# A change to a kernel

A Trainium2 kernel in Tile. Each change is traced through the code before it is run; then its result is given, and at the end why.

## The inputs

From the reference program:

~~~python
D_MODEL = 1024
BATCH = 1
SEQ = 1024
DEPTH = 1
D_MIX = D_MODEL
RET_WIDTH = D_MIX // 2
RET_HEADS = 4
RET_HEAD_DIM = RET_WIDTH // RET_HEADS
RET_CHUNK = 128
ROPE_BASE = 10000.0
SSM_WIDTH = D_MIX - RET_WIDTH
SSM_GROUP = 16
SSM_GROUPS = SSM_WIDTH // SSM_GROUP
SSM_STATE = 64
DT_MIN = 1e-3
DT_MAX = 1e-1
D_FF = 4 * D_MODEL
NORM_EPS = 1e-6
IN_COLS = 4 * RET_WIDTH + SSM_WIDTH
_first_inputs = first_inputs
CTX_LEN = 256
GRID_W = 64
D_SSM = D_MODEL
SSM_HEADDIM = 64
SSM_HEADS = D_SSM // SSM_HEADDIM
SSM_GROUPS_2 = 2
D_STATE = 128
D_CONV = 5
CHUNK = 128
D_POOL = D_MODEL
POOL_WINDOWS = (2, 4, 8, 16)
POOL_GROUP = D_POOL // len(POOL_WINDOWS)
D_MIX_2 = D_SSM + D_POOL
D_XBC = D_SSM + 2 * SSM_GROUPS_2 * D_STATE
D_IN_PROJ = D_SSM + D_XBC + 2 * SSM_HEADS + D_POOL
D_FF_2 = 4 * D_MODEL
EPS = 1e-6
IN_SPLITS = (D_SSM, D_SSM + D_XBC, D_SSM + D_XBC + 2 * SSM_HEADS)
_first_inputs_2 = second_inputs
_narrow_inputs = second_inputs
_drawn_inputs = setup_inputs
def setup_inputs(seed=0):
    out = dict(first_inputs(seed))
    for name, value in second_inputs(seed + 1).items():
        if name != "x":
            out[name + "_2"] = value
    return out
def setup_inputs(seed=0):
    import zlib
    import numpy as np
    out = dict(_drawn_inputs(seed))
    spreads = {}
    factors = {}
    for name, (base, spread) in spreads.items():
        noise = np.random.default_rng([zlib.crc32(name.encode()), seed]).standard_normal(out[name].shape)
        drawn = base * np.exp(spread * noise) if base else spread * noise
        out[name] = __import__('jax').numpy.asarray(drawn.astype(out[name].dtype))
    for name, factor in factors.items():
        out[name] = (out[name] * factor).astype(out[name].dtype)
    return out
~~~

## The kernel

This version passes the check below. Parts that the changes do not touch are left out, as marked.

~~~python
import math
from contextlib import ExitStack
import concourse.bass as bass
# ... lines 4 to 9 stand in the diff
ALU = mybir.AluOpType
MULT, ADD, SUB = ALU.mult, ALU.add, ALU.subtract
P = 128
MAGIC = float(1.5 * 2**23)
EPS = 1e-6
# ... lines 15 to 18 left out
WINDOWS = (2, 4, 8, 16)
def flat(ap):
    return ap.rearrange("p a b -> p (a b)")
class Pipe:
    def __init__(self, makers, period):
        self.makers, self.period, self.tick, self.active = list(makers), period, 0, []
    def step(self):
        if self.makers and self.tick % self.period == 0:
            self.active.append(self.makers.pop(0)())
        self.tick += 1
        self.active = [g for g in self.active if next(g, self) is not self]
    def busy(self):
        return bool(self.active or self.makers)
class Kern:
    def __init__(self, tc, ctx, A, out, dbg=None):
        self.tc, self.nc, self.A, self.out, self.dbg = tc, tc.nc, A, out, dbg or {}
# ... lines 35 to 37 left out
        self.cst = e(tc.tile_pool(name="cst", bufs=1))
        self.wp = e(tc.tile_pool(name="wp", bufs=1))
        self.ap = e(tc.tile_pool(name="act", bufs=1))
        self.dr = e(tc.tile_pool(name="dr", bufs=1, space=bass.MemoryType.DRAM))
        self.psp = e(tc.tile_pool(name="ps", bufs=1, space=bass.MemoryType.PSUM))
        nc = self.nc
        self.ident = self.const("ident", [P, P])
        self.mhalf = self.cst.tile([P, 16], F32, name="mhalf")
        nc.vector.memset(self.mhalf, -0.5)
        self.x1 = self.dr.tile([8, P, 1024], F32, name="x1d")
        self.x2 = self.dr.tile([8, P, 1024], F32, name="x2d")
        self.x3 = self.dr.tile([8, P, 1024], F32, name="x3d")
        self.hc_d = self.dr.tile([P, 8, 256], F32, name="hc_d")
        self.ada_d = self.dr.tile([8, 1024], F32, name="ada_d")
    def const(self, name, shape, pool=None):
        t = (pool or self.cst).tile(shape, F32, name="c_" + name)
        self.nc.sync.dma_start(t, self.A[name])
        return t
# ... lines 56 to 58 left out
    def row(self, src, n, pool, tag=None, bufs=1):
        t = pool.tile([P, n], F32, tag=tag or "row", name="row", bufs=bufs)
        self.nc.sync.dma_start(t, src.to_broadcast([P, n]))
        return t
    def small(self, n=1):
        return self.cst.tile([P, 16], F32, tag="small", name="small", bufs=12)[:, 0:n]
    def ps(self, tag="mm"):
        bufs = {"mm": 3, "tr": 2, "aux": 3}[tag]
        return self.psp.tile([P, 512], F32, tag=tag, name="ps_" + tag, bufs=bufs)
    def wunit(self, src):
        nc = self.nc
        raw = self.wp.tile([P, 1024], F32, tag="raw", name="raw", bufs=2)
        nc.sync.dma_start(raw, src)
        hi = self.wp.tile([P, 1024], F32R, tag="whi", name="whi", bufs=5)
        lo = self.wp.tile([P, 1024], F32R, tag="wlo", name="wlo", bufs=5)
        nc.scalar.copy(hi, raw)
        nc.vector.tensor_tensor(lo, raw, hi.bitcast(F32), SUB)
        return hi, lo
    def actT(self):
        return (self.ap.tile([P, 8, 512], F32R, tag="ah", name="ah", bufs=2),
                self.ap.tile([P, 8, 512], F32R, tag="al", name="al", bufs=2))
    def mm3(self, ps, ah, al, bh, bl, first, last):
        mm = self.nc.tensor.matmul
        mm(ps, ah, bh, start=first, stop=False)
        mm(ps, ah, bl, start=False, stop=False)
        mm(ps, al, bh, start=False, stop=last)
    def split(self, hi, lo, src):
        self.nc.scalar.copy(hi, src)
        self.nc.vector.tensor_tensor(lo, src, hi.bitcast(F32), SUB)
    def rstd(self, ss, n, out=None):
        c = ss.shape[1]
        ms = self.small(c)
        self.nc.vector.tensor_scalar(ms, ss, 1.0 / n, EPS, MULT, ADD)
        r = self.small(c) if out is None else out
        self.nc.gpsimd.tensor_tensor(r, ms, self.mhalf[:, 0:c], ALU.pow)
        return r
    def sumsq(self, src, junk):
        ss = self.small(1)
        self.nc.scalar.activation(junk, src, AF.Square, accum_out=ss)
        return ss
    def transposes(self, src, dst_hi, dst_lo, tok, k0=0, nk=8):
        nc = self.nc
        for q in range(nk // 4):
            ps = self.ps("tr").rearrange("p (a b) -> p a b", b=P)
            for j in range(4):
                c = (4 * q + j) * P
                nc.tensor.transpose(ps[:, j], src[:, c:c + P], self.ident)
            ks = slice(k0 + 4 * q, k0 + 4 * q + 4)
            self.split(dst_hi[:, ks, tok], dst_lo[:, ks, tok], ps)
    def norm_T(self, src, pool, a_row, sh_row, xT, t):
        nc = self.nc
        h = pool.tile([P, 1024], F32, tag="p4", name="nh", bufs=3)
        r = self.rstd(self.sumsq(src, h), 1024)
        nc.vector.scalar_tensor_tensor(h, src, r, a_row, MULT, MULT)
        if sh_row is not None:
            (nc.vector if t % 2 else nc.gpsimd).tensor_tensor(h, h, sh_row, ADD)
        hi, lo = xT
        self.transposes(h, hi, lo, slice(t * P, t * P + P))
    def mark(self, first):
        bb = self.nc.cur_bb.bb.instructions
        want = {E.DVE, E.Activation} if first else {E.PE}
        todo = set(want)
        for i in reversed(bb):
            if i.engine in todo:
                self.anchor[i.engine] = i.name
                todo.discard(i.engine)
                if not todo:
                    break
    def side(self, step):
        n0 = len(self.nc.cur_bb.bb.instructions)
        step()
        for i in self.nc.cur_bb.bb.instructions[n0:]:
            a = self.anchor.get(i.engine)
            if a is not None:
                self.tc.add_manual_dep(i, a, mybir.DependencyInfo(mybir.DependencyClass.NoSync,
                                                                  mybir.DependencyReason.DATA), reason="side")
    def stationary(self, unit, xT, ps, c0=0, nk=8, n=512, kk0=0):
        wh, wl = unit
        xh, xl = xT
        for kt in range(nk):
            c = slice(c0 + kt * P, c0 + kt * P + P)
            self.mm3(ps[:, 0:n], wh[:, c], wl[:, c], xh[:, kk0 + kt, 0:n], xl[:, kk0 + kt, 0:n],
                     kt == 0, kt == nk - 1)
    def moving(self, src, xTs, evac):
        units = [self.wunit(src[i]) for i in range(4)]
        for t in range(8):
            self.mark(True)
            xh, xl = xTs[t // 4]
            tok = slice((t % 4) * P, (t % 4) * P + P)
            ps = self.ps("mm")
            for kt in range(8):
                wh, wl = units[kt // 2]
                c = slice((kt % 2) * 512, (kt % 2) * 512 + 512)
                self.mm3(ps, xh[:, kt, tok], xl[:, kt, tok], wh[:, c], wl[:, c], kt == 0, kt == 7)
# ... lines 153 to 167 stand in the diff
                hh = pool.tile([P, 512], F32R, tag="hh", name="hh", bufs=4)
# ... lines 169 to 180 stand in the diff
                    for i in range(2):
                        self.mm3(ps, hid[i][0][:, ts], hid[i][1][:, ts], ws[i][0][:, ns], ws[i][1][:, ns],
                                 i == 0, i == 1)
                    a = acc[t][:, ns]
                    if b == 0:
# ... lines 186 to 193 stand in the diff
            h0 = ff1(u1, 0)
            if pend:
                ff2(b - 1, 1, *pend)
            if side is not None:
                next(side, None)
            if b < nb - 1:
                h1 = ff1(u1, 1)
            u2 = [self.wunit(w2[2 * b + i]) for i in range(2)]
            ff2(b, 0, h0, u2)
            if b == nb - 1:
                h1 = ff1(u1, 1)
            if side is not None:
# ... lines 206 to 211 stand in the diff
        n = x.shape[1]
        def T(nm, dt=F32):
            return pool.tile([P, n], dt, tag=tag, name="pe_" + nm, bufs=bufs)
        xc, k, r, q = T("xc"), T("k"), T("r"), T("q")
# ... lines 216 to 230 left out
        if minus1 is not None:
# ... lines 232 to 234 left out
        n, bufs = b.shape[1], NP2
# ... lines 236 to 261 left out
    def cmul(self, eng, outr, outi, ar, ai, br, bi, t):
        eng.tensor_tensor(outr, ar, br, MULT)
        eng.tensor_tensor(t, ai, bi, MULT)
        eng.tensor_tensor(outr, outr, t, SUB)
        eng.tensor_tensor(outi, ar, bi, MULT)
        eng.tensor_tensor(t, ai, br, MULT)
        eng.tensor_tensor(outi, outi, t, ADD)
    def prenorm1(self, xTs):
        with self.tc.tile_pool(name="p0", bufs=1, reuse_waits="tile") as p0:
            g = None
            for t in range(8):
                x = p0.tile([P, 1024], F32, tag="x", name="x", bufs=4)
                self.nc.sync.dma_start(x, self.A["x"][t])
                if g is None:
                    g = self.row(self.A["norm_mix_pre"], 1024, p0)
                self.norm_T(x, p0, g, None, xTs[t // 4], t % 4)
    def s5_params(self, p):
        nc, v = self.nc, self.nc.vector
        A = self.A
# ... lines 281 to 286 left out
        sgn = self.const("sgn", [P, 1], p)
# ... lines 288 to 298 left out
        self.psincos(p, flat(ang), sn, cs, cm1)
# ... lines 300 to 344 left out
        v.tensor_scalar(flat(lrs), flat(pw), sgn, None, MULT)
        v.tensor_scalar(flat(lin), flat(pi), -1.0, None, MULT)
        sns = T("sns", 256).rearrange("p (m g) -> p m g", g=32)
        v.tensor_scalar(flat(sns), flat(sn), sgn, None, MULT)
        tabs = []
        for nm, n, first in (("j", 16, 1), ("i", 8, 5)):
# ... lines 351 to 356 left out
            while m < n:
# ... lines 358 to 364 left out
    def s5_part(self, p, e, U_d, Y_d):
        nc, v, g = self.nc, self.nc.vector, self.nc.gpsimd
        A, s5 = self.A, self.s5
# ... lines 368 to 378 left out
        def combine(out, x, y, tr, ti, n):
            sh = [P, 4, n, 16]
            bx, by = (z.unsqueeze(2).to_broadcast(sh) for z in (x, y))
# ... lines 382 to 388 left out
        CL = p.tile([P, 4, 9, 16], F32, tag="p4", name="s5cl", bufs=4)
# ... lines 390 to 394 left out
        ps = quads("tr")
# ... lines 396 to 399 left out
        ps = quads("aux")
# ... lines 401 to 422 left out
        ps = quads("aux")
# ... lines 424 to 451 left out
        ps = quads("aux")
# ... lines 453 to 460 left out
    def retention_chunk(self, p, n, q, k, v, st, yr, sg_d):
# ... lines 462 to 465 left out
        for src, dst in ((k, kT), (q, qT)):
            ps = b3(self.ps("tr"))
            for h in range(NH):
                nc.tensor.transpose(ps[:, h], src[:, h], self.ident)
            nc.scalar.copy(dst, ps)
        sg = T("sg")
        nc.sync.dma_start(flat(sg), sg_d[n])
        yield
        ps = b3(self.ps("aux"))
# ... lines 475 to 491 left out
        yield
# ... lines 493 to 527 left out
    def block1_mix(self, xTs, mixTs):
        nc, d, g = self.nc, self.nc.vector, self.nc.gpsimd
        A = self.A
# ... lines 531 to 533 left out
        with self.tc.tile_pool(name="pa", bufs=1, reuse_waits="tile") as p:
            self.triu = self.const("triu", [P, P], p)
            units = [self.wunit(A["w_u"][ct]) for ct in range(4)]
            uTs = [p.tile([P, 8, P], F32, tag="p4", name="uT", bufs=4) for ct in range(4)]
            ud = U_d.rearrange("(s c) g n -> s c g n", c=16)
            for h in range(2):
                for ct in range(4):
                    ps = self.ps("mm")
                    self.stationary(units[ct], xTs[h], ps)
# ... lines 543 to 548 left out
            st = dict(cos=self.const("cos", [P, 8, 64], p), sin=self.const("sin", [P, 8, 64], p),
                      gC=self.const("gC", [P, NH], p), xi=self.const("xi", [P, NH], p),
                      xi2=self.const("xi2", [P, NH], p), vs=self.const("vs", [P, NH], p),
                      gain=self.row(A["ret_gn_gain"], 512, p).rearrange("p (h c) -> p h c", h=NH), R=None)
            self.s5_params(p)
            self.s5_d = self.const("s5_d", [P, 32], p)
            s5 = Pipe([lambda e=e: self.s5_part(p, e, U_d, Y_d) for e in range(8)], 3)
            ret = Pipe([], 1)
            vt, kt, yr = {}, {}, {}
            def step():
                ret.step()
                s5.step()
# ... lines 561 to 564 left out
            def ek(t, ps):
                kt[t] = self.rope(p, ps, t, st)
            def eq(t, ps):
                q = self.rope(p, ps, t, st)
                ret.makers.append(lambda: self.retention_chunk(p, t, q, kt.pop(t), vt.pop(t), st, yr, sg_d))
# ... lines 570 to 573 left out
            for src, evac in (("w_gate", eg), ("w_v", ev), ("w_k", ek), ("w_q", eq)):
                for _ in self.moving(A[src], xTs, evac):
                    self.side(step)
            while s5.busy() or ret.busy():
                self.side(step)
            mixTs += [self.actT(), self.actT()]
            for t in range(8):
                hi, lo = mixTs[t // 4]
                self.transposes(flat(yr[t]), hi, lo, slice((t % 4) * P, (t % 4) * P + P), 0, 4)
            yT = [[], []]
            yd = Y_d.rearrange("(t c) g n -> c t g n", c=16)
            for ct in range(4):
                raw = p.tile([P, 8, P], F32, tag="p4", name="yraw", bufs=4)
                for gl in range(8):
                    nc.sync.dma_start(raw[gl * 16:gl * 16 + 16], yd[:, :, ct * 8 + gl])
                for h in range(2):
                    hi = p.tile([P, 512], F32R, tag="p2", bufs=NP2, name="yhi")
                    lo = p.tile([P, 512], F32R, tag="p2", bufs=NP2, name="ylo")
                    src = raw[:, :, 64 * h:64 * h + 64]
                    v8 = lambda z: z.rearrange("p (n t) -> p t n", t=8)
                    nc.scalar.copy(v8(hi), src)
                    d.tensor_tensor(v8(lo), src, v8(hi).bitcast(F32), SUB)
                    yT[h].append((hi, lo))
            units = [self.wunit(A["w_glu"][ct]) for ct in range(4)]
            for h in range(2):
                for ct, (wh, wl) in enumerate(units):
                    pa, pb = self.ps("mm"), self.ps("mm")
                    for ps, o in ((pb, 4), (pa, 0)):
                        for kt_ in range(4):
                            c = slice((o + kt_) * P, (o + kt_) * P + P)
                            self.mm3(ps, wh[:, c], wl[:, c], yT[h][kt_][0], yT[h][kt_][1], kt_ == 0, kt_ == 3)
                    sg = p.tile([P, 512], F32, tag="p2", bufs=NP2, name="glu")
                    nc.scalar.activation(sg, pb, AF.Sigmoid)
# ... lines 607 to 613 stand in the diff
            def f(t, ps):
                if n == 0:
# ... lines 616 to 642 stand in the diff
        cols = []
        for nm in ("c_col", "cc_col"):
            raw = self.const(nm, [P, 8])
            c = self.cst.tile([P, 8], F32, name="s" + nm)
# ... lines 647 to 668 stand in the diff
                nc.sync.dma_start(b, A["b_ada"][:, jn * 512:jn * 512 + 512])
                v.tensor_tensor(b, ps[0:1], b, ADD)
                if j in gains:
                    g = p.tile([P, 512], F32, tag="r", name="ag", bufs=2)[0:1]
                    nc.sync.dma_start(g, A[gains[j]][:, ns])
                    if j in (1, 4):
                        v.scalar_tensor_tensor(b, b, 1.0, g, ADD, MULT)
# ... lines 676 to 688 stand in the diff
            yield
            for q in range(2):
                ps = self.ps("tr").rearrange("p (a b) -> p a b", b=P)
                for i in range(4):
# ... lines 693 to 697 left out
            yield
    def conv_stage(self, pc, xTs):
        nc, d, g = self.nc, self.nc.vector, self.nc.gpsimd
        A = self.A
        self.xs_d = self.dr.tile([10, P, 1024], F32, name="xs_d")
# ... lines 703 to 708 stand in the diff
            for q in range(2):
                raw = p.tile([P, 4, 256], F32, tag="hcr", name="hcr", bufs=2)
                nc.sync.dma_start(raw, self.hc_d[:, 4 * q:4 * q + 4])
                self.split(hc[0][:, 4 * q:4 * q + 4], hc[1][:, 4 * q:4 * q + 4], raw)
            W = 1286
            post = Pipe([], 1)
            for group in ((12, 8, 9), (0, 1, 2), (3, 4, 5), (6, 7, 10), (11,)):
                units, xps = {}, {}
                for u in group:
                    units[u] = self.wunit(A["w_xbc"][u])
                    xps[u] = xp = p.tile([P, W], F32, tag="xp", name="xp", bufs=4)
                    for c in (0, 258, 1284):
                        g.memset(xp[:, c:c + 2], 0.0)
                    if u in (10, 11):
                        g.memset(xp[:, 2:258], 0.0)
                for xT, n, c0 in ((xTs[0], 512, 260), (hc, 256, 2), (xTs[1], 512, 772)):
                    for u in group:
                        if n == 256 and u in (10, 11):
                            continue
                        self.mark(True)
                        ps = self.ps("mm")
                        self.stationary(units[u], xT, ps, n=n)
                        self.mark(False)
                        nc.scalar.copy(xps[u][:, c0:c0 + n], ps[:, 0:n])
                        if c0 == 772:
                            post.makers.append(lambda u=u, xp=xps[u]: self.conv_unit(pc, p, u, xp, cw, cb))
                        self.side(post.step)
            while post.busy():
                self.side(post.step)
    def conv_unit(self, pc, p, u, xp, cw, cb):
        nc, d = self.nc, self.nc.vector
        if u == 12:
            yield from self.dt_stage(pc, p, xp)
            return
        y = p.tile([P, 1286], F32, tag="cy", name="cy", bufs=3)[:, 0:1282]
        d.tensor_scalar(y, xp[:, 0:1282], cw[:, u, 0:1], cb[:, u:u + 1], MULT, ADD)
        for k in range(1, 5):
            d.scalar_tensor_tensor(y, xp[:, k:k + 1282], cw[:, u, k:k + 1], y, MULT, ADD)
        nc.scalar.activation(y, y, AF.Silu)
        yield
        yield
        if u >= 8:
            nc.sync.dma_start(self.bcT_d[u - 8], y[:, 258:1282])
        if u < 10:
            tok = p.tile([P, 10, P], F32, tag="ctok", name="ctok", bufs=2)
            for q, (a, b) in enumerate(((0, 4), (4, 8), (8, 10))):
# ... lines 755 to 759 left out
            yield
            dst = self.xs_d[:, :, u * P:u * P + P] if u < 8 else self.B_d[:, :, (u - 8) * P:(u - 7) * P]
            nc.sync.dma_start(dst.rearrange("t p c -> p t c"), tok)
    def dt_stage(self, pc, p, dtT):
        nc, d, g = self.nc, self.nc.vector, self.nc.gpsimd
        A = self.A
# ... lines 766 to 768 left out
        ps = self.ps("tr")
# ... lines 770 to 773 left out
        yield
        bias = self.row(A["dt_bias"], 32, p, "dtb")
# ... lines 776 to 790 left out
        d.tensor_tensor(flat(dt), q, m, ADD)
        al = self.row(A["a_log"], 32, p, "alog")
        a = p.tile([P, 32], F32, name="aneg")
        self.pexp(p, al, a, None, "dtt", 10)
# ... lines 795 to 801 stand in the diff
        h3 = lambda ps, i: ps[:, 160 * i:160 * i + 160].rearrange("p (c h) -> p c h", h=16)
        cs, la, ex, w, dec = ([None, None] for _ in range(5))
        for i in range(2):
            r = p.tile([P, 10, 16], F32, tag="dAi", name="dAi", bufs=2)
            g.tensor_scalar(r, t3(dA)[:, :, 16 * i:16 * i + 16], 1.0, 0.0, MULT, ADD)
            nc.tensor.matmul(pc_[:, 160 * i:160 * i + 160], self.triu2 if i == 0 else tril, flat(r), start=True, stop=True)
            nc.tensor.matmul(pl[:, 160 * i:160 * i + 160], ones, flat(r), start=True, stop=True)
# ... lines 809 to 816 left out
        yield
        for i in range(2):
            pt = self.ps("tr")
            nc.tensor.transpose(pt[:, 0:P], flat(cs[i][:, 2:10]), self.ident)
            rt = p.tile([P, P], F32, tag="acsT", name="acsT", bufs=2)
            nc.scalar.copy(rt, pt[:, 0:P])
# ... lines 823 to 826 left out
    def ssd_parts(self, p):
# ... lines 828 to 831 left out
        def T(nm):
            return p.tile([P, 1024], F32, tag="p4", name="sd" + nm, bufs=NP4)
        st = self.sst = {"F": None, "B": None}
        order = [("F", 0), ("F", 1), ("B", 1), ("B", 0)] + [("B", c + 2) for c in range(7, -1, -1)]
        dsk = self.row(self.A["d_skip"], 16, p, "dsk")
        def load(ci):
            xs = p.tile([P, 1024], F32, tag="xs", name="xs", bufs=2)
            nc.sync.dma_start(xs, self.xs_d[ci])
            B = p.tile([P, 256], F32, tag="Bt", name="Bt", bufs=3)
            nc.sync.dma_start(B, self.B_d[ci])
            return xs, B
        def state_part(k, ci):
# ... lines 844 to 846 left out
            if k == "B" and ci == 2:
                yield
                nc.sync.dma_start(self.sb_d[0], st["B"])
                return
            xs, B = load(ci)
            xw = T("xw")
            g.tensor_tensor(h64(xw), h64(xs), hb(S["w"][i][:, ci]), MULT)
            yield
# ... lines 855 to 857 left out
            yield
        def fwd(c, gr):
            ci = c + 2
            hs, gs = slice(gr * 8, gr * 8 + 8), slice(gr * 512, gr * 512 + 512)
            sh = [P, 8, P]
            if gr == 0:
                xs, B = load(ci)
# ... lines 865 to 870 left out
                self.cur[c] = xs, B, bcT, sBin, y, CB, coef
            xs, B, bcT, sBin, y, CB, coef = self.cur[c]
            rows = []
            for i in range(2):
                r = p.tile([P, 8, P], F32, tag="rows", name="rows", bufs=3)
                k0 = c * 16 + gr * 8
                nc.sync.dma_start(flat(r), self.rows_d[i].rearrange("k t -> (k t)").unsqueeze(0)[
                    :, k0 * P:(k0 + 8) * P].to_broadcast([P, 1024]))
                rows.append(r)
            En = T("E").rearrange("p (h t) -> p h t", h=8)
            D = T("D").rearrange("p (h t) -> p h t", h=8)
            g.tensor_tensor(En, rows[0], S["cs"][0][:, ci, hs].unsqueeze(2).to_broadcast(sh), SUB)
            for h in range(8):
                hh = gr * 8 + h
                nc.scalar.activation(D[:, h], self.triu2, AF.Identity, bias=S["dt"][:, ci, 16 + hh:17 + hh],
                                     scale=S["dd"][:, ci, hh:hh + 1])
            yield
            if gr == 0:
# ... lines 889 to 899 left out
                g.tensor_tensor(h64(y), h64(xs), hb(coef), MULT)
                xw = self.xws[c] = T("xw")
                g.tensor_tensor(h64(xw), h64(xs), hb(S["w"][0][:, ci]), MULT)
            for h in range(8):
                hh = gr * 8 + h
                d.scalar_tensor_tensor(En[:, h], rows[1][:, h], S["cs"][1][:, ci, hh:hh + 1], En[:, h], SUB, ALU.min)
            nc.scalar.activation(En, En, AF.Exp)
            yield
            d.tensor_tensor(En, En, CB[:, gr:gr + 1].to_broadcast(sh), MULT)
            d.tensor_tensor(En, En, D, MULT)
            for i, s in ((0, st["F"]), (1, sBin)):
                po = self.ps("aux")
                nc.tensor.matmul(po, bcT[:, 2 + gr], s[:, gs], start=True, stop=True)
                for h in range(8):
                    hh = gr * 8 + h
                    hc = slice(hh * 64, hh * 64 + 64)
                    d.scalar_tensor_tensor(y[:, hc], po[:, h * 64:h * 64 + 64], S["ex"][i][:, ci, hh:hh + 1], y[:, hc],
                                           MULT, ADD)
            yield
            py = self.ps("aux")
            for h in range(8):
                hh = gr * 8 + h
                nc.tensor.matmul(py[:, h * 64:h * 64 + 64], En[:, h], xs[:, hh * 64:hh * 64 + 64],
                                 start=True, stop=True)
            d.tensor_tensor(y[:, gs], y[:, gs], py, ADD)
            if gr == 1:
                if c < 7:
                    self.advance(p, "F", ci, self.xws[c], B)
                yield
# ... lines 929 to 932 left out
    def advance(self, p, k, ci, xw, B):
# ... lines 934 to 936 left out
        n = p.tile([P, 1024], F32, tag="p4", name="sds", bufs=NP4)
        if s is not None:
            g.tensor_tensor(h64(n), h64(s), self.ssd["dec"][i][:, ci].unsqueeze(2).to_broadcast([P, 16, 64]), MULT)
        for gr in range(2):
# ... lines 941 to 943 left out
            if s is None:
# ... lines 945 to 948 left out
    def block2_mix(self, xTs, yTs):
        nc, d, g = self.nc, self.nc.vector, self.nc.gpsimd
        A = self.A
# ... lines 952 to 956 left out
        with self.tc.tile_pool(name="pc", bufs=1, reuse_waits="tile") as pc:
            self.triu2 = self.const("triu", [P, P], pc)
            self.conv_stage(pc, xTs)
            with self.tc.tile_pool(name="sd", bufs=1, reuse_waits="tile") as p:
                w_row = self.row(A["ssm_norm_w"], 1024, p, "wrow")
                states, fwd = self.ssd_parts(p)
                ssd = Pipe(states + fwd, 1)
# ... lines 964 to 967 left out
                def ez1(t, ps):
                    y = p.tile([P, 1024], F32, tag="p4", name="yg", bufs=NP4)
                    nc.sync.dma_start(y, self.y_d[t])
                    z = p.tile([P, 1024], F32, tag="p4", name="z1", bufs=NP4)
# ... lines 972 to 978 left out
                    r = self.rstd(ss, 512)
                    for i in range(2):
                        c = slice(512 * i, 512 * i + 512)
# ... lines 982 to 985 left out
                def step():
                    n[0] += 1
                    want = n[0] * NSTEP // 24
                    while n[1] < want:
                        ssd.step()
                        n[1] += 1
                NSTEP = len(ssd.makers) + 4
                for _ in self.moving(A["w_z"][0], xTs, ez0):
                    self.side(step)
                for c0 in (0, 4):
                    units = [self.wunit(A["w_u2"][ct]) for ct in range(c0, c0 + 4)]
                    for h in range(2):
                        for i in range(4):
                            self.mark(True)
                            ps = self.ps("mm")
                            self.stationary(units[i], xTs[h], ps)
                            self.mark(False)
# ... lines 1003 to 1005 left out
                            self.side(step)
                while ssd.busy():
                    self.side(ssd.step)
                for t, _ in enumerate(self.moving(A["w_z"][1], xTs, ez1)):
                    if t % 4 == 3:
                        yTs.append(self.actT())
                        for i in range(t - 3, t + 1):
                            self.transposes(y2.pop(i), *yTs[-1], slice((i % 4) * P, (i % 4) * P + P))
# ... lines 1014 to 1027 stand in the diff
                nc.scalar.copy(c[:, :, hw:64 + hw], u)
                r = bx[1][:, 0:(16 + w) * 64].rearrange("p (r x) -> p r x", x=64)
                g.memset(r[:, 0:hw], 0.0)
                g.memset(r[:, 16 + hw:16 + w], 0.0)
                n, s = 64 + w, 1
                while s < w:
# ... lines 1034 to 1036 left out
                    eng.tensor_tensor(o, c[:, :, 0:k], c[:, :, s:s + k], ADD)
                    s *= 2
                n, s = 16 + w, 1
                while s < w:
                    n -= s
                    k = 16 if 2 * s == w else n
                    eng.tensor_tensor(r[:, 0:k], r[:, 0:k], r[:, s:s + k], ADD)
                    s *= 2
                m = r[:, 0:16]
                rc3 = rc.rearrange("p (r x) -> p r x", x=64)
                eng.tensor_tensor(m, m, rc3, MULT)
                eng.tensor_tensor(u, m, u, SUB)
                for h in range(2):
                    hi = p.tile([P, 512], F32R, tag="dh", name="dh", bufs=8)
                    lo = p.tile([P, 512], F32R, tag="dl", name="dl", bufs=8)
                    self.split(hi, lo, flat(u)[:, h * 512:h * 512 + 512])
                    self.dpool[gi, kt, h] = (hi, lo)
            yield
    def pool_mm(self, p, h, pmT, psc, units):
        nc, d = self.nc, self.nc.vector
        hi, lo = pmT
        for gi in range(4):
            wh, wl = units[gi // 2]
            for dt_ in range(2):
                ps = self.ps("mm")
                for kt in range(2):
                    c0 = (gi % 2) * 512 + kt * 256 + dt_ * P
                    c = slice(c0, c0 + P)
                    xh, xl = self.dpool[gi, kt, h]
                    self.mm3(ps, wh[:, c], wl[:, c], xh, xl, kt == 0, kt == 1)
                k = gi * 2 + dt_
                nc.scalar.activation(hi[:, k], ps, AF.Copy, scale=psc[:, k:k + 1])
                d.scalar_tensor_tensor(lo[:, k], ps, psc[:, k:k + 1], hi[:, k].bitcast(F32), MULT, SUB)
    def out_y(self, yTs, pmTs):
        nc = self.nc
        A = self.A
        self.part_d = self.dr.tile([8, P, 1024], F32, name="part_d")
        with self.tc.tile_pool(name="py", bufs=1, reuse_waits="tile") as p:
            psc = self.const("pool_scale", [P, 8], p)
            prep = self.pool_prep(p)
            def evac(n):
                def f(t, ps):
                    o = p.tile([P, 512], F32, tag="po", name="po", bufs=2)
                    nc.scalar.copy(o, ps)
# ... lines 1081 to 1088 stand in the diff
                if t % 4 == 3:
                    units = [self.wunit(A["w_pool"][i]) for i in range(2)]
                    pmTs.append(self.actT())
# ... lines 1092 to 1146 stand in the diff
    return np.ascontiguousarray(w.reshape(k // P, P, n // P, P).transpose(2, 1, 0, 3)).reshape(n // P, P, k)
def _moving(w):
    import numpy as np
    k, n = w.shape
    a = w.reshape(k // 256, 2, P, n // 512, 512).transpose(3, 0, 2, 1, 4)
    return np.ascontiguousarray(a).reshape(n // 512, k // 256, P, 1024)
def prepare(I):
    import numpy as np
    I = {k: np.asarray(v) for k, v in I.items()}
# ... lines 1156 to 1160 left out
    R["triu"] = np.triu(np.ones((P, P), f))
    R["tril"] = np.tril(np.ones((P, P), f))
    R["sgn"] = np.concatenate([np.ones((64, 1), f), -np.ones((64, 1), f)])
    for n in ("norm_mix_pre", "norm_mix_post", "ret_gn_gain", "norm_mlp_pre", "norm_mlp_post"):
        R[n] = I[n]
    w = I["w_in"][0]
    for i, n in enumerate(("w_q", "w_k", "w_v", "w_gate")):
# ... lines 1168 to 1191 left out
    R["w_out"] = _moving(I["w_out"][0])
    R["w_ff1"] = _stationary(I["w_ff1"][0])
    R["w_ff2"] = I["w_ff2"][0].reshape(32, P, 1024)
# ... lines 1195 to 1215 left out
    rc = []
    for wd in WINDOWS:
        cnt = lambda n: (np.clip(np.arange(n) + wd // 2, 0, n) - np.clip(np.arange(n) - wd // 2, 0, n)).astype(np.float64)
        rc.append((1.0 / np.outer(cnt(16), cnt(64))).astype(f).reshape(-1))
    R["rcnt"] = np.stack(rc)
    wo = I["w_out_2"][0]
    R["w_o2y"], R["w_o2p"] = _moving(wo[:1024]), _moving(wo[1024:])
    R["w_mlp1"] = _stationary(I["w_mlp1_2"][0])
    R["w_mlp2"] = I["w_mlp2_2"][0].reshape(32, P, 1024)
    return {k: cc(v) for k, v in R.items()}
def kernel(**inputs):
    import concourse.bacc as bacc
    from concourse.bass_utils import run_bass_kernel_spmd
    arrays = prepare(inputs)
    nc = bacc.Bacc("TRN2", target_bir_lowering=False, num_devices=1)
    A = {k: nc.dram_tensor("in_" + k, v.shape, mybir.dt.from_np(v.dtype), kind="ExternalInput").ap()
         for k, v in arrays.items()}
# ... lines 1233 to 1238 left out
~~~

## The check

Each version is built for the chip and then run in the instruction-level simulator with its race detector on. The run must end, and the outputs must be finite and agree with the reference within bounds. A version can fail by a data race, a semaphore race, a deadlock, NaN or inf, wrong values, a read of memory that it has not written, or a refusal by the build. The simulator fills memory that was never written with NaN and refuses most reads of bytes that still belong to an earlier tile. Tile gives a tile its slot at its first write; tiles of one tag take their slots in the order in which the code first writes them, while other ready work may be reordered; a deadlock over slots is found when the kernel is built.

## Change 1, to the kernel above

~~~diff
--- before.py
+++ after.py
@@ -4,6 +4,7 @@
 import concourse.tile as tile
 from concourse import mybir
 F32 = mybir.dt.float32
+BF16 = mybir.dt.bfloat16
 F32R = mybir.dt.float32r
 I32 = mybir.dt.int32
 AF = mybir.ActivationFunctionType
@@ -153,15 +154,17 @@
             self.mark(False)
             evac(t, ps)
             yield
-    def ffn(self, xTs, w1, w2, pool, finish, side=None):
+    def ffn(self, xTs, w1, w2, pool, finish, fin, side=None):
         nc = self.nc
         acc = [None] * 8
         nb = 16
         def ff1(units, h):
             out = []
             for u in units:
+                self.mark(True)
                 ps = self.ps("mm")
                 self.stationary(u, xTs[h], ps)
+                self.mark(False)
                 r = pool.tile([P, 512], F32, tag="r", name="r", bufs=2)
                 nc.scalar.activation(r, ps, AF.Relu)
                 nc.gpsimd.tensor_tensor(r, r, r, MULT)
@@ -169,12 +172,16 @@
                 hl = pool.tile([P, 512], F32R, tag="hl", name="hl", bufs=4)
                 self.split(hh, hl, r)
                 out.append((hh, hl))
+                if fin.busy():
+                    self.side(fin.step)
+                    self.side(fin.step)
             return out
         def ff2(b, h, hid, ws):
             for t in range(4 * h, 4 * h + 4):
                 if b == 0:
                     acc[t] = pool.tile([P, 1024], F32, tag=f"acc{t}", name=f"acc{t}", bufs=1)
                 ts = slice((t % 4) * P, (t % 4) * P + P)
+                self.mark(True)
                 for n in range(2):
                     ns = slice(n * 512, n * 512 + 512)
                     ps = self.ps("aux" if n else "mm")
@@ -186,8 +193,11 @@
                         nc.vector.tensor_copy(a, ps)
                     else:
                         nc.vector.tensor_tensor(a, a, ps, ADD)
+                self.mark(False)
                 if b == nb - 1:
-                    finish(t, acc[t])
+                    fin.makers.append(lambda: finish(t, acc[t]))
+                if fin.busy():
+                    self.side(fin.step)
         pend = None
         for b in range(nb):
             u1 = [self.wunit(w1[2 * b + i]) for i in range(2)]
@@ -206,6 +216,8 @@
                 next(side, None)
             pend = (h1, u2)
         ff2(nb - 1, 1, *pend)
+        while fin.busy():
+            fin.step()
     def pexp(self, pool, x, out, minus1=None, tag="p2", bufs=None):
         bufs = bufs or NP2
         v = self.nc.vector
@@ -607,7 +619,7 @@
                     d.tensor_tensor(sg, sg, pa, MULT)
                     hi, lo = mixTs[h]
                     self.split(hi[:, 4 + ct], lo[:, 4 + ct], sg)
-    def out_proj(self, pool, blocks, mixTs, partial, finish):
+    def out_proj(self, pool, blocks, mixTs, partial, finish, fin):
         nc = self.nc
         acc = {}
         def evac(n):
@@ -616,27 +628,53 @@
                     acc[t] = pool.tile([P, 1024], F32, tag=f"acc{t}", name=f"acc{t}", bufs=1)
                 a = acc[t][:, n * 512:n * 512 + 512]
                 if partial is not None:
-                    pt = pool.tile([P, 512], F32, tag="part", name="part", bufs=2)
+                    pt = pool.tile([P, 512], F32, tag="r", name="part", bufs=2)
                     nc.sync.dma_start(pt, partial[t][:, n * 512:n * 512 + 512])
                     nc.vector.tensor_tensor(a, ps, pt, ADD)
                 else:
                     nc.vector.tensor_copy(a, ps)
                 if n == 1:
-                    finish(t, acc[t])
+                    fin.makers.append(lambda: finish(t, acc[t]))
             return f
         for n in range(2):
-            yield from self.moving(blocks[n], mixTs, evac(n))
-    def residual(self, pool, t, acc, g_row, x_src, x_dst):
-        nc = self.nc
-        x = pool.tile([P, 1024], F32, tag="xin", name="xin", bufs=2)
+            for _ in self.moving(blocks[n], mixTs, evac(n)):
+                self.side(fin.step)
+                self.side(fin.step)
+    def finish(self, pool, t, acc, g_row, x_src, x_dst, norm=None):
+        nc, d, g = self.nc, self.nc.vector, self.nc.gpsimd
+        x = pool.tile([P, 1024], F32, tag="xin", name="xin", bufs=4)
         nc.sync.dma_start(x, x_src[t])
-        j = pool.tile([P, 1024], F32, tag="p4", name="rj", bufs=3)
-        r = self.rstd(self.sumsq(acc, j), 1024)
-        nc.vector.scalar_tensor_tensor(acc, acc, r, g_row, MULT, MULT)
-        nc.gpsimd.tensor_tensor(x, x, acc, ADD)
-        if x_dst is not None:
-            nc.sync.dma_start(x_dst[t], x)
-        return x
+        junk = lambda: pool.tile([P, 1024], BF16, tag="araw", name="junk", bufs=2)
+        r = self.rstd(self.sumsq(acc, junk()), 1024)
+        yield
+        d.scalar_tensor_tensor(acc, acc, r, g_row(), MULT, MULT)
+        g.tensor_tensor(x, x, acc, ADD)
+        yield
+        nc.sync.dma_start(x_dst[t], x)
+        if norm is None:
+            return
+        a_row, sh_row, xT = norm
+        r = self.rstd(self.sumsq(x, junk()), 1024)
+        yield
+        j = pool.tile([P, 1024], F32, tag="p4", name="nh", bufs=2)
+        d.scalar_tensor_tensor(j, x, r, a_row(), MULT, MULT)
+        if sh_row is not None:
+            (d if t % 2 else g).tensor_tensor(j, j, sh_row(), ADD)
+        yield
+        self.transposes(j, *xT(t // 4), slice((t % 4) * P, (t % 4) * P + P))
+    def lazy(self, src, pool):
+        box = []
+        def get():
+            if not box:
+                box.append(self.row(src, 1024, pool, "rowt", 3))
+            return box[0]
+        return get
+    def lazy_act(self, out):
+        def get(h):
+            while len(out) <= h:
+                out.append(self.actT())
+            return out[h]
+        return get
     def ada(self, p):
         nc, v = self.nc, self.nc.vector
         A = self.A
@@ -647,22 +685,22 @@
             nc.scalar.activation(c, raw, AF.Silu)
             cols.append(c)
         gains = {1: "pre_mix_g", 2: "post_mix_g", 4: "pre_mlp_g", 5: "post_mlp_g"}
-        for jn in range(12):
+        jobs = [(jn, cols[0], jn // 2) for jn in range(12)]
+        jobs[4:4] = [(jn, cols[1], 6 + jn // 2) for jn in range(4)]
+        for jn, c, r in jobs:
             j, n = jn // 2, jn % 2
             ns = slice(n * 512, n * 512 + 512)
-            todo = [(cols[0], j)] + ([(cols[1], 6 + j)] if j < 2 else [])
-            accs = [p.tile([P, 512], F32, tag="aacc", name="aacc", bufs=2) for _ in todo]
+            acc = p.tile([P, 512], F32, tag="aacc", name="aacc", bufs=1)
             for kt in range(8):
                 w = p.tile([P, 512], F32, tag="araw", name="araw", bufs=2)
                 nc.sync.dma_start(w, A["w_ada"][kt * P:kt * P + P, jn * 512:jn * 512 + 512])
-                for (c, _), acc in zip(todo, accs):
-                    if kt == 0:
-                        v.tensor_scalar(acc, w, c[:, 0:1], None, MULT)
-                    else:
-                        v.scalar_tensor_tensor(acc, w, c[:, kt:kt + 1], acc, MULT, ADD)
-                if kt in (3, 7):
+                if kt == 0:
+                    v.tensor_scalar(acc, w, c[:, 0:1], None, MULT)
+                else:
+                    v.scalar_tensor_tensor(acc, w, c[:, kt:kt + 1], acc, MULT, ADD)
+                if kt == 3:
                     yield
-            for (_, r), acc in zip(todo, accs):
+            if True:
                 ps = self.ps("tr")
                 nc.tensor.matmul(ps[0:1], self.ones[:, 0:1], acc, start=True, stop=True)
                 b = p.tile([P, 512], F32, tag="r", name="ab", bufs=2)[0:1]
@@ -676,13 +714,14 @@
                     else:
                         v.tensor_tensor(b, b, g, MULT)
                 nc.sync.dma_start(self.ada_d[r:r + 1, ns], b)
-        yield
+            if jn % 2:
+                yield
         for t in range(2):
-            x = p.tile([P, 1024], F32, tag="xin", name="cx", bufs=2)
+            x = p.tile([P, 1024], F32, tag="xin", name="cx", bufs=4)
             nc.sync.dma_start(x, A["ctx"][t])
             a_row = self.row(self.ada_d[7:8], 1024, p, "rowt", 3)
             s_row = self.row(self.ada_d[6:7], 1024, p, "rowt", 3)
-            h = p.tile([P, 1024], F32, tag="p4", name="ch", bufs=3)
+            h = p.tile([P, 1024], F32, tag="p4", name="ch", bufs=2)
             r = self.rstd(self.sumsq(x, h), 1024)
             v.scalar_tensor_tensor(h, x, r, a_row, MULT, MULT)
             v.tensor_tensor(h, h, s_row, ADD)
@@ -703,6 +742,7 @@
         self.B_d = self.dr.tile([10, P, 256], F32, name="B_d")
         self.bcT_d = self.dr.tile([4, P, 1024], F32, name="bcT_d")
         with self.tc.tile_pool(name="cv", bufs=1, reuse_waits="tile") as p:
+            p.tile([P, 1286], F32, tag="xp", name="xp", bufs=4)
             cw = self.const("conv_w", [P, 12, 5], p)
             cb = self.const("conv_b", [P, 12], p)
             hc = (p.tile([P, 8, 256], F32R, name="hch"), p.tile([P, 8, 256], F32R, name="hcl"))
@@ -795,7 +835,8 @@
         dA = T("dA")
         d.scalar_tensor_tensor(t3(dA), dt, -1.0, a.unsqueeze(1).to_broadcast([P, 10, 32]), MULT, MULT)
         S = self.ssd = dict(dt=dt)
-        tril, ones = self.const("tril", [P, P], p), self.ones
+        tril, ones = self.const("tril", [P, P], p), p.tile([P, P], F32, name="ones2")
+        g.memset(ones, 1.0)
         pc_, pl = self.ps("aux"), self.ps("aux")
         yield
         yield
@@ -1014,14 +1055,14 @@
     def pool_prep(self, p):
         nc, d, g = self.nc, self.nc.vector, self.nc.gpsimd
         self.dpool = {}
-        for gi, w in enumerate(WINDOWS):
+        for gi, w in reversed(list(enumerate(WINDOWS))):
             rc = self.row(self.A["rcnt"][gi:gi + 1], 1024, p, "rc", 2)
             for kt in range(2):
                 u = p.tile([P, 16, 64], F32, tag="bu", name="bu", bufs=2)
                 nc.sync.dma_start(flat(u), self.u_d[gi * 2 + kt])
                 hw = w // 2
-                eng = [d, g][kt]
-                bx = [p.tile([P, 2048], F32, tag="bx", name="bx", bufs=3) for _ in range(2)]
+                eng = g if (gi, kt) in ((3, 1), (1, 1)) else d
+                bx = [p.tile([P, 2048], F32, tag="bx", name="bx", bufs=4) for _ in range(2)]
                 c = bx[0][:, 0:16 * (64 + w)].rearrange("p (r x) -> p r x", x=64 + w)
                 g.memset(c[:, :, 0:hw], 0.0)
                 g.memset(c[:, :, 64 + hw:64 + w], 0.0)
@@ -1081,8 +1122,7 @@
                     nc.sync.dma_start(self.part_d[t][:, n * 512:n * 512 + 512], o)
                 return f
             for t, _ in enumerate(self.moving(A["w_o2y"][0], yTs, evac(0))):
-                if t % 2:
-                    next(prep, None)
+                self.side(lambda: next(prep, None))
             for _ in prep:
                 pass
             for t, _ in enumerate(self.moving(A["w_o2y"][1], yTs, evac(1))):
@@ -1092,55 +1132,44 @@
                     self.pool_mm(p, t // 4, pmTs[-1], psc, units)
     def run(self):
         nc, tc, A = self.nc, self.tc, self.A
-        self.ones = self.cst.tile([P, P], F32, name="ones")
+        self.ones = self.cst.tile([P, 1], F32, name="ones")
         nc.vector.memset(self.ones, 1.0)
         xTs = [self.actT(), self.actT()]
         self.prenorm1(xTs)
         mixTs = []
         self.block1_mix(xTs, mixTs)
-        hTs = []
+        hTs, cTs, yTs, pmTs, mTs = [], [], [], [], []
         with tc.tile_pool(name="pb", bufs=1, reuse_waits="tile") as pb:
-            g_post = self.row(A["norm_mix_post"], 1024, pb, "rowt", 3)
-            g_pre = self.row(A["norm_mlp_pre"], 1024, pb, "rowt", 3)
-            def fin_mix(t, acc):
-                if t % 4 == 0:
-                    hTs.append(self.actT())
-                x = self.residual(pb, t, acc, g_post, A["x"], self.x1)
-                self.norm_T(x, pb, g_pre, None, hTs[t // 4], t % 4)
-            for _ in self.out_proj(pb, [A["w_out"][0], A["w_out"][1]], mixTs, None, fin_mix):
-                pass
-            cTs, rows = [], {}
-            def fin_ffn(t, acc):
-                if not rows:
-                    rows["g"] = self.row(A["norm_mlp_post"], 1024, pb, "rowt", 3)
-                    rows["a"] = self.row(self.ada_d[1:2], 1024, pb, "rowt", 3)
-                    rows["s"] = self.row(self.ada_d[0:1], 1024, pb, "rowt", 3)
-                if t % 4 == 0:
-                    cTs.append(self.actT())
-                x = self.residual(pb, t, acc, rows["g"], self.x1, self.x2)
-                self.norm_T(x, pb, rows["a"], rows["s"], cTs[t // 4], t % 4)
-            self.ffn(hTs, A["w_ff1"], A["w_ff2"], pb, fin_ffn, self.ada(pb))
-        yTs, pmTs, mTs = [], [], []
+            self.early_tags(pb, True)
+            fin = Pipe([], 1)
+            g_post, g_pre = self.lazy(A["norm_mix_post"], pb), self.lazy(A["norm_mlp_pre"], pb)
+            to = self.lazy_act(hTs)
+            self.out_proj(pb, A["w_out"], mixTs, None,
+                          lambda t, acc: self.finish(pb, t, acc, g_post, A["x"], self.x1, (g_pre, None, to)), fin)
+            to(1)
+            g_post2 = self.lazy(A["norm_mlp_post"], pb)
+            a1, s1 = self.lazy(self.ada_d[1:2], pb), self.lazy(self.ada_d[0:1], pb)
+            to2 = self.lazy_act(cTs)
+            self.ffn(hTs, A["w_ff1"], A["w_ff2"], pb,
+                     lambda t, acc: self.finish(pb, t, acc, g_post2, self.x1, self.x2, (a1, s1, to2)),
+                     fin, self.ada(pb))
         self.block2_mix(cTs, yTs)
         self.out_y(yTs, pmTs)
         with tc.tile_pool(name="pd", bufs=1, reuse_waits="tile") as pd:
-            g1 = self.row(self.ada_d[2:3], 1024, pd, "rowt", 3)
-            a2 = self.row(self.ada_d[4:5], 1024, pd, "rowt", 3)
-            s2 = self.row(self.ada_d[3:4], 1024, pd, "rowt", 3)
-            def fin_mix2(t, acc):
-                if t % 4 == 0:
-                    mTs.append(self.actT())
-                x = self.residual(pd, t, acc, g1, self.x2, self.x3)
-                self.norm_T(x, pd, a2, s2, mTs[t // 4], t % 4)
-            for _ in self.out_proj(pd, [A["w_o2p"][0], A["w_o2p"][1]], pmTs, self.part_d, fin_mix2):
-                pass
-            rows = {}
-            def fin_out(t, acc):
-                if not rows:
-                    rows["g"] = self.row(self.ada_d[5:6], 1024, pd, "rowt", 3)
-                x = self.residual(pd, t, acc, rows["g"], self.x3, None)
-                nc.sync.dma_start(self.out[t], x)
-            self.ffn(mTs, A["w_mlp1"], A["w_mlp2"], pd, fin_out)
+            self.early_tags(pd, False)
+            fin = Pipe([], 1)
+            g1, a2, s2 = (self.lazy(self.ada_d[i:i + 1], pd) for i in (2, 4, 3))
+            to = self.lazy_act(mTs)
+            self.out_proj(pd, A["w_o2p"], pmTs, self.part_d,
+                          lambda t, acc: self.finish(pd, t, acc, g1, self.x2, self.x3, (a2, s2, to)), fin)
+            to(1)
+            g2 = self.lazy(self.ada_d[5:6], pd)
+            self.ffn(mTs, A["w_mlp1"], A["w_mlp2"], pd,
+                     lambda t, acc: self.finish(pd, t, acc, g2, self.x3, self.out), fin)
+    def early_tags(self, p, ada):
+        for tag, dt, n in (("hh", F32R, 4), ("hl", F32R, 4), ("r", F32, 2)) + (
+                (("araw", F32, 2), ("aacc", F32, 1)) if ada else ()):
+            p.tile([P, 512], dt, tag=tag, name=tag, bufs=n)
 def _stationary(w):
     import numpy as np
     k, n = w.shape
~~~

### Trace

1. Hunks in order.
- `BF16` is added.
- `ffn` takes `fin`, adds `mark` calls, and steps `fin` in `ff1`, in `ff2` and in a final drain.
- `out_proj`: `part` moves to tag `r`, with two `fin.step` calls per token tile.
- `residual` becomes the generator `finish`: `xin` 4 slots, bf16 `junk` on `araw`, `p4` 2 slots. `lazy` and `lazy_act` allocate `rowt` and `ah`/`al` tiles late.
- `ada`: 16 jobs, `aacc` 1 slot, yields moved, `xin` 4, `p4` 2.
- `conv_stage`: one unwritten `xp` tile.
- `dt_stage`: its own `ones2`.
- `pool_prep`: `gi` runs 3, 2, 1, 0, a new engine choice, `bx` 4 slots. Tags `dh` and `dl` stay at 8.
- `out_y`: `prep` is advanced on every `t` through `side`.
- `run`: `ones` becomes `[P, 1]`, new wiring, `early_tags`.

2. Does `lambda: finish(t, acc[t])` in `ff2` bind a late `t`? The pipe has period 1, and `self.side(fin.step)` follows the append, so `makers.pop(0)()` runs with the current `t` if the queue was empty. `out_proj` pops each maker in the same trip, so it was. In `out_proj`, `t` is a parameter of `f`.

3. Is `hTs` complete before it is read? `finish` with `norm` takes 5 steps.
- In `out_proj` with n=1, tile 0 transposes during trip 2 and tile 3 during trip 5.
- After trip 7, tile 6 has 1 step left and tile 7 has 3.
- `ff1(u1, 0)` reads `hTs[0]` only and gives 4 steps, so both finish before `ff1(u1, 1)` is traced.
- At b=15, tiles 0 to 3 get 4, 3, 2 and 1 steps in `ff2(15, 0)` and finish inside `ff1(u1, 1)`. Tiles 4 to 7 finish in the drain loop.
- At most four `xin` tiles are live, against 4 slots.

4. Do the `ah` slots cycle in `out_proj`? `hTs[0]` needs the slot of `mixTs[0]`, released after trip 3's matmuls. Those need only an `mm` slot, freed by the evacuation, which is traced outside `side` and gets no anchor edge. `hTs[1]` and trip 7 follow the same pattern, so the main stream never depends on side work here.

5. `ada`. There are 16 yields at `kt == 3`, 8 for odd `jn` and 4 in the context loop, 28 in total against 32 `next` calls. Rows 0, 1, 6 and 7 are written by jobs 0 to 7, before `a1`, `s1`, `a_row` and `s_row` load them. The context jobs have `j = jn // 2` of 0 or 1 and `r` of 6 or 7, as before. On `rowt` (3 slots), `g_post` dies in trip 7 of `out_proj` and `g_pre` at b=0, the four context rows by b=14, and then `g_post2`, `a1` and `s1` take three.

6. Operands. `junk` is 1024 × 2 = 2048 bytes, the size of an `araw` tile. `accum_out` is an fp32 `small` tile. The Trainium skill, ScalarE activation tables, states that the accumulator adds the fp32 results, so `ss` keeps its precision. `ones[:, 0:1]` fits `[P, 1]`, and `g.memset(ones, 1.0)` writes `ones2` in SBUF before its matmul. Any other use of `self.ones` would be in lines left out. How the builder treats the never-written tiles is not shown.

7. Space while `pb` is open, in bytes per partition.
- `wp`: 12 × 4096 = 49152.
- `act`: 4 × 16384 = 65536.
- `pb`: acc 32768, `xin` 16384, `p4` 8192, `rowt` 12288, `r` 4096, `hh` and `hl` 16384, `araw` 4096, `aacc` 2048, total 96256.
- `cst`: 512 + 64 + 768 + about 32 + 128 = 1504.

The sum is 212448. The Trainium skill, SBUF, gives about 208 KiB usable, which is 212992. The printed tiles fit by only a few hundred bytes; lines 35 to 37, 56 to 58 and 693 to 697 are left out. Pool `py` comes to about 84 KiB, below `pb`.

8. The `dh` slots. `pool_prep` writes one `dh` tile per `(gi, kt, h)`, which is 4 × 2 × 2 = 16 tiles on `bufs=8`, and the same for `dl`. Their last readers are in `pool_mm`, `xh, xl = self.dpool[gi, kt, h]`, called with h=0 at t=3 and h=1 at t=7, each with `for gi in range(4)`. Sixteen tiles on eight slots in passing code needs explaining. In the old order:
- gi 0 and gi 1 take the 8 slots. `pool_mm` h=0 reads them and frees 4, which go to gi 2.
- gi 2 at h=0 frees 2, which go to (3,0,0) and (3,0,1).
- The two `mm` tiles of gi 3 start on kt=0 and hold two of the three banks.
- The third bank serves trips 4 to 7 and then h=1, gi 0, which frees the slots for (3,1,0).

The old code resolves because its write order matches its read order.

9. Does the reversed order resolve? Writes now go (3,0,0), (3,0,1), (3,1,0), (3,1,1), then the four tiles of gi 2, and the 8 slots are full. (1,0,0) is ninth and (0,0,0) is thirteenth.
- The first `mm` tile of `pool_mm` h=0 is gi 0, `dt_` 0. Its first write is `mm(ps, ah, bh, start=first, stop=False)`, which reads `dpool[0, 0, 0]`.
- That tile needs five `dh` releases.
- A release needs the matmuls of gi 2 or gi 3, whose `mm` tiles come later in the code. Tiles of one tag are first written in code order, so they cannot start before gi 0's.
- The h=1 readers and trips 4 to 7 are later `mm` tiles as well.

The `whi` tag (5 slots) adds a second edge. The four `w_o2y[1]` units and `w_pool[0]` fill it, and `w_pool[1]`, which gi 2 and gi 3 need, gets a slot only after gi 0 and gi 1 or trip 7 finish. The cycle is `mm`(gi 0) → `dh`(0,0,0) → release of a gi 2 or gi 3 tile → later `mm` tile → `mm`(gi 0). No printed line breaks it.

10. Remaining places. `eng` is GpSimd or VectorE on SBUF operands `c`, `r`, `u` and `rc`, which is legal for both. `prep` yields four times against eight `next(prep, None)` calls, and the later ones return `None`. In `pd`, each `part` tile on tag `r` is read by its own add before `ff1` takes the tag. `g1`, `a2` and `s2` fill `rowt` and are dead by b=0, long before `g2`. `finish` without `norm` stores to `self.out[t]` on its third step.

11. Weighing. The slot cycle on `dh` and `dl` in `out_y` follows from printed lines and holds on every schedule, and a slot deadlock is found when the kernel is built. The other candidate is a refusal for space in `pb`, where the printed tiles leave only a few hundred bytes; that would need an unseen tile and is only possible. The forecast is a deadlock reported at build time, caused by the reversed window order in `pool_prep`.

Verdict before the run: it deadlocks (chance of passing: 7 in 100).

### Result

The version deadlocked.

~~~text
DeadlockException: Deadlock detected!
Tile bu_14055 (needed by I-14056, InstDMACopy from kernel.py::1062) is waiting for a slot of tag 'bu' (without tag= or offset=, a tile's tag is its name) of pool 'py' (bufs=2); all of that tag's slots are held by bu_13979, bu_14002.
Tile whi_14353 (needed by I-14355, InstTensorCopy from kernel.py::75) is waiting for a slot of tag 'whi' (without tag= or offset=, a tile's tag is its name) of pool 'wp' (bufs=5); all of that tag's slots are held by whi_14211, whi_14217, whi_14223, whi_14229, whi_14347.
Tile dh_13994 (needed by I-13996, InstTensorCopy from kernel.py::87) is waiting for a slot of tag 'dh' (without tag= or offset=, a tile's tag is its name) of pool 'py' (bufs=8); all of that tag's slots are held by dh_13834, dh_13838, dh_13861, dh_13865, dh_13916, dh_13920, dh_13941, dh_13945.
Tile raw_14549 (needed by I-14550, InstDMACopy from kernel.py::72) is waiting for a slot of tag 'raw' (without tag= or offset=, a tile's tag is its name) of pool 'wp' (bufs=2); all of that tag's slots are held by raw_14351, raw_14543.
If the tiles on a line above must be live at the same time, raise bufs= for their tag or give some of them another tag.
  line 1263, in kernel: with tile.TileContext(nc) as tc:
~~~

## Trying a fix

Step 9 found it: dh_13994, the ninth dh tile, is (1,0,0), blocked by eight gi 3 and gi 2 tiles. whi_14353 is w_pool[1], behind whi_14347. This repair matches read and weight-load order to the kept reversed write order; restoring the window loop would undo that change.

~~~diff
--- before.py
+++ after.py
@@ -1097,6 +1097,6 @@
         nc, d = self.nc, self.nc.vector
         hi, lo = pmT
-        for gi in range(4):
-            wh, wl = units[gi // 2]
+        for gi in reversed(range(4)):
+            wh, wl = units[1 - gi // 2]
             for dt_ in range(2):
                 ps = self.ps("mm")
@@ -1128,5 +1128,5 @@
             for t, _ in enumerate(self.moving(A["w_o2y"][1], yTs, evac(1))):
                 if t % 4 == 3:
-                    units = [self.wunit(A["w_pool"][i]) for i in range(2)]
+                    units = [self.wunit(A["w_pool"][i]) for i in (1, 0)]
                     pmTs.append(self.actT())
                     self.pool_mm(p, t // 4, pmTs[-1], psc, units)
~~~

At h=0, gi 3 and gi 2 free four dh slots for gi 1, whose readers free two for (0,0,0) and (0,0,1). The third mm bank serves trips 4 to 7 and then h=1 gi 3, which frees slots for (0,1,0). Loading w_pool[1] first fits the five whi slots, and all column and output indices stay. No space is added. The remaining risk is a later fault that this deadlock hid. Chance of passing: 87 in 100.

The patched version passed the check.

The run confirms the mirrored read and weight-load order together; neither hunk was tested alone, and the patched version was not run on a chip. This cures the fault. The reversed preparation order and all slot counts stay. It gives up only the old consumer order: window 0 is now multiplied last in each half. Restoring the loop order in `pool_prep` would be another place to mend, at the cost of that part of the change.

## Why change 1 failed

The deciding rule is the check's: tiles of one tag are first written in code order, and a full tag gives a slot only after a release. The first tile that a consumer reads must therefore not wait for a release by a reader that cannot run before it. Here the `mm` tiles of the later readers come after that of gi 0 in the code, so none of them can start first. Before the change, `pool_prep` and `pool_mm` both ran the windows upward, so each read freed slots for the next writes. No legal schedule exists for these slots with the two orders opposed.

On a chip. The build stops while the instructions are being ordered, so no program exists and nothing reaches a chip.

The trace in hindsight. Steps 8 and 9 decided it, and they hold: sixteen tiles on eight slots, opposed orders, and the `whi` edge. The pass of the patched version, with mirrored reads and loads on unchanged slot counts, bears them out.

Step 8's account of how the old order resolves is not run step by step. The trace did not foresee the `bu` and `raw` lines, which are consequences. The second candidate, space in `pb`, is settled: the patch adds no tile and changes no slot count, and the patched version passed.

To carry over. When a producer loop is reordered and its tag has fewer slots than tiles, list the write order against the consumer's read order, and check that the first tile read gets a slot without a release from readers that are held behind it, as a shared tag of the consumer's outputs can hold them. A later reader that is free to run first does no harm. Check the order in which the consumer's weights take their slots as well.
